# A change to a kernel

A Trainium2 kernel in raw Bass. Each change is traced through the code before it is run; then its result is given, and at the end why.

## The inputs

From the reference program:

~~~python
D_MODEL = 1024
BATCH = 1
SEQ = 256
DEPTH = 2
D_FF = 2816
N_EVEN = (DEPTH + 1) // 2
N_ODD = DEPTH // 2
N_ADA = 9
EPS = 1e-6
NEG_INF = -1e30
Q_BLOCK = 128
CONV_WIDTH = 512
CONV_GROUPS = 8
CONV_TAPS = 3
MLA_HEADS = 8
MLA_NOPE = 64
MLA_ROPE = 32
MLA_V = 64
Q_LORA = 256
KV_LORA = 128
ROPE_THETA = 10000.0
HY_IN = 3 * CONV_WIDTH + Q_LORA + KV_LORA + MLA_ROPE
HY_MIX = CONV_WIDTH + MLA_HEADS * MLA_V
NSA_HEADS = 16
NSA_KV_HEADS = 2
NSA_GROUP = NSA_HEADS // NSA_KV_HEADS
NSA_DK = 64
CMP_BLOCK = 32
CMP_STRIDE = 16
CMP_HID = 128
SLC_BLOCK = 64
N_SEL = 8
WINDOW = 512
FORCE_SCORE = 1e4
NSA_KV_W = 2 * NSA_KV_HEADS * NSA_DK
NSA_IN = NSA_HEADS * NSA_DK + 3 * NSA_KV_W + 3 * NSA_HEADS
N_MIXERS = 2
CONV_WIDTH_2 = 31
N_HEADS = 8
HEAD_DIM = 64
QK_WIDTH = N_HEADS * 2 * HEAD_DIM
V_WIDTH = N_HEADS * 2 * HEAD_DIM
RMS_EPS = 1e-6
SUBLN_EPS = 1e-5
LN_EPS = 1e-5
N_CONV_LAYERS = (DEPTH + 1) // 2
N_ATTN_LAYERS = DEPTH // 2
_drawn_inputs = setup_inputs
def setup_inputs(seed=0):
    out = dict(first_inputs(seed))
    for name, value in second_inputs(seed + 1).items():
        if name != "x":
            out[name + "_2"] = value
    return out
def setup_inputs(seed=0):
    import zlib
    import numpy as np
    out = dict(_drawn_inputs(seed))
    spreads = {}
    factors = {'norm_g': 3.615,
     'hy_q_norm': 8.0,
     'hy_kv_norm': 8.0,
     'nsa_cmp_pe': 21.264,
     'nsa_gate_b': 23.262,
     'attn_lambda_q1_2': 6.694,
     'attn_lambda_q2_2': 3.944,
     'conv_b_pw1_2': 2.667,
     'conv_ln_b_2': 2.809}
    for name, (base, spread) in spreads.items():
        noise = np.random.default_rng([zlib.crc32(name.encode()), seed]).standard_normal(out[name].shape)
        drawn = base * np.exp(spread * noise) if base else spread * noise
        out[name] = __import__('jax').numpy.asarray(drawn.astype(out[name].dtype))
    for name, factor in factors.items():
        out[name] = (out[name] * factor).astype(out[name].dtype)
    return out
~~~

## The kernel

This version passes the check below. Parts that the changes do not touch are left out, as marked.

~~~python
import math
from contextlib import ExitStack
import numpy as np
import concourse.bass as bass
from concourse import mybir
F32 = mybir.dt.float32
F32R = mybir.dt.float32r
BF16 = mybir.dt.bfloat16
I32 = mybir.dt.int32
ALU = mybir.AluOpType
ACT = mybir.ActivationFunctionType
AXX = mybir.AxisListType.X
P = 128
T = 256
TT = T // P
# ... lines 16 to 33 left out
    at = 0
# ... lines 35 to 44 left out
CON = {"ident": 0, "causal": 128, "dist": 256, "cmp": 768, "row_ok": 798, "inv": 800, "sign": 801}
NCON = 802
NCMP = (T - 32) // 16 + 1
SLOPES = [2.0 ** (-8.0 * (h + 1.0) / 8) for h in range(8)]
def constants():
# ... lines 50 to 53 left out
    for t in range(TT):
# ... lines 55 to 63 left out
    def take(self, name, n=1):
        v = self.get(name, 0)
        self[name] = v + n
        return v
def program(nc, x_in, pos_in, vec_in, con_in, ada_in, stream_in, out):
    ctx = ExitStack()
    with ctx:
        def sb(name, shape, dt=F32):
            return ctx.enter_context(nc.sbuf_tensor(name, shape, dt))
        def ps(name, shape):
            return ctx.enter_context(nc.psum_tensor(name, shape, F32))
        def sem(name):
            return ctx.enter_context(nc.semaphore(name))
        raw = [sb(f"raw{s}", [P, SLAB]) for s in range(3)]
        hi = [sb(f"hi{s}", [P, SLAB], F32R) for s in range(3)]
        lo = [sb(f"lo{s}", [P, SLAB], F32R) for s in range(3)]
        ada_raw = sb("ada_raw", [P, 2, 2 * SLAB])
        ada_acc = sb("ada_acc", [P, PAIR * P])
        x = sb("x", [P, KD, T])
        hf = sb("hf", [P, KD, T])
        h_hi = sb("h_hi", [P, KD, T], F32R)
        h_lo = sb("h_lo", [P, KD, T], F32R)
        silu = sb("silu", [P, 2 * T])
        gf = sb("gf", [P, 2 * T])
        g_hi = sb("g_hi", [P, 2 * T], F32R)
# ... lines 89 to 96 stand in the diff
        gain = sb("gain", [P, KD])
        gate = sb("gate", [P, KD])
        ident = sb("ident", [P, P])
        ones = {n: sb(f"ones{n}", [P, P]) for n in (1024, 256, 128)}
        one = sb("one", [P, 2])
        ident_b = sb("ident_b", [P, P], BF16)
        causal_b = sb("causal_b", [P, P], BF16)
        dist_b = sb("dist_b", [P, TT, T], BF16)
        cmp_b = sb("cmp_b", [P, TT, NCMP], BF16)
        slope_b = sb("slope_b", [P, 8, P], BF16)
        zero_b = sb("zero_b", [P, 512], BF16)
        small = sb("small", [P, 208])
        pe_hi = sb("pe_hi", [P, 64], F32R)
        pe_lo = sb("pe_lo", [P, 64], F32R)
        hid = sb("hid", [P, 2, 2 * NCMP])
        hid_b = sb("hid_b", [P, 2])
        qT = sb("qT", [P, KD, T])
        kT = sb("kT", [P, KD, T])
        vt = sb("vt", [P, TT, D])
        ot = sb("ot", [P, TT, D])
        pr = sb("pr", [P, 3, 2 * T])
        pT = sb("pT", [P, 2, 2 * T])
        nmax = sb("nmax", [P, 4, 4])
        sums = sb("sums", [P, 2, 8])
        rec = sb("rec", [P, 8])
        gates = sb("gates", [P, TT, 48])
        Y = ps("Y", [P, KD, T])
# ... lines 124 to 129 stand in the diff
        pos_loaded = sem("pos_loaded")
        raw_in = [sem(f"raw_in{s}") for s in range(3)]
        hi_done = [sem(f"hi_done{s}") for s in range(3)]
        lo_done = [sem(f"lo_done{s}") for s in range(3)]
        used = [sem(f"used{s}") for s in range(3)]
        ada_in_ = [sem(f"ada_in{s}") for s in range(2)]
        ada_mac = sem("ada_mac")
        ada_cols = sem("ada_cols")
        ada_mod = sem("ada_mod")
        act_ready = sem("act_ready")
        const_ready = sem("const_ready")
# ... lines 141 to 146 stand in the diff
        silu_done = sem("silu_done")
        gf_done = sem("gf_done")
        ghi_done = sem("ghi_done")
        glo_done = sem("glo_done")
        dve_link = sem("dve_link")
        act_link = sem("act_link")
        stored = sem("stored")
        rope_in = sem("rope_in")
        rope_ready = sem("rope_ready")
        res_ready = sem("res_ready")
        read_act = sem("read_act")
        read_dve = sem("read_dve")
        u_copied = sem("u_copied")
        cu_done = sem("cu_done")
        yc_done = sem("yc_done")
        lat_u = sem("lat_u")
        lat_hi = sem("lat_hi")
# ... lines 164 to 181 left out
        cen_ready = sem("cen_ready")
# ... lines 183 to 198 left out
        for n in range(6):
# ... lines 200 to 202 left out
            plan.append(("add", n))
        plan.append(("final",))
        for n in range(6):
# ... lines 206 to 208 left out
            plan.append(("add", 6 + n))
        plan.append(("end",))
        NSLAB = sum({"ffn": 3 * NSTEP, "hybrid": 14, "nsa": 16, "conformer": 12, "diff": 16}.get(kind, 0)
                    for kind, *_ in plan)
# ... lines 213 to 218 left out
        def out_bank(bt):
            return M if bt % 2 == 0 else N
# ... lines 221 to 226 left out
        def mla_groups():
            gs = []
            for t in range(TT):
                for h in range(0, 8, 2):
                    nk = (t + 1) * P
                    gs.append(dict(
                        units=[(qT[0:96, h + u, t * P:(t + 1) * P], kT[0:96, h + u, 0:nk],
                                [(t * P, ident_b[:, :], causal_b[:, :])]) for u in range(2)],
                        nk=nk, room=T, tiles=t + 1, batch=t, scale=1.0, sums=h,
# ... lines 236 to 238 left out
        def nsa_groups():
            gs, bt = [], 0
            for t in range(TT):
                for g in range(2):
                    for branch in range(3):
                        if branch == 0:
                            for h in range(0, 8, 4):
                                us = []
                                for u in range(4):
                                    head = g * 8 + h + u
                                    us.append((qT[:, head // 2, t * P:(t + 1) * P],
# ... lines 250 to 254 left out
                        else:
                            nk = (t + 1) * P
                            for h in range(0, 8, 2):
                                us = []
                                for u in range(2):
                                    head = g * 8 + h + u
                                    us.append((qT[:, head // 2, t * P:(t + 1) * P],
# ... lines 262 to 269 left out
        def diff_groups():
            gs = []
            for t in range(TT):
                for h in range(8):
                    gs.append(dict(
                        units=[(qT[:, h, t * P:(t + 1) * P], kz[:, h, m, :],
                                [(0, slope_b[:, h, :], dist_b[:, t, :])]) for m in range(2)],
                        nk=T, room=T, tiles=TT, batch=t * 4 + h // 2, sums=(h % 2) * 2,
                        pv=[(((h % 2) * 2 + m) * P, [vt[:, j, h * P:(h + 1) * P] for j in range(TT)])
# ... lines 279 to 283 left out
        def _(sp):
# ... lines 285 to 293 left out
            def load_ada(buf, q, done):
                if done is not None:
                    sp.wait_ge(ada_mac, done)
                sp.dma_start(ada_raw[:, buf, :], ada_in[bass.ds(q, 1), :, :].rearrange("a p n -> (a p) n")
                             ).then_inc(ada_in_[buf], 16)
            def begin():
# ... lines 300 to 303 left out
                sp.dma_start(hf[:, :, :].rearrange("p k t -> p (k t)")[:, 0:NCON], con_in).then_inc(con_loaded, 16)
                sp.dma_start(qT[:, 0, :].bitcast(I32), pos_in.partition_broadcast(P)).then_inc(pos_loaded, 16)
                load_ada(0, 2, KD)
                load_ada(1, 3, 2 * KD)
            def ffn(f):
# ... lines 309 to 315 left out
                def step(i, ada):
                    for r, (slot, n) in enumerate(ring):
# ... lines 318 to 320 left out
                def steps(lo_i, hi_i, ada):
                    with sp.Fori(lo_i, hi_i) as i:
                        step(i, ada)
                first = 1
                if j0 < 3:
                    step(1, n_ada > 0)
# ... lines 327 to 334 left out
            def mixer(n):
                for _ in range(n):
# ... lines 337 to 348 left out
            steps = {"begin": begin, "ffn": ffn, "hybrid": hybrid, "nsa": lambda: mixer(16),
                     "conformer": lambda: mixer(12), "diff": lambda: mixer(16), "end": end,
                     "add": lambda n: c.take("x_new", KD), "final": lambda: c.take("x_new", KD)}
# ... lines 352 to 355 left out
        def _(pe):
            c = Count()
            def slab():
                j = c.take("slab")
                pe.wait_ge(lo_done[j % 3], j // 3 + 1)
                return hi[j % 3], lo[j % 3], used[j % 3]
            def cols(q):
                pe.wait_ge(ada_mac, q * KD + KD)
                for j in range(PAIR):
                    mm = nc.tensor.matmul(M[:, j:j + 1], ada_acc[:, j * P:(j + 1) * P], one[:, 0:1],
                                          start=True, stop=True)
                mm.then_inc(ada_cols, 1)
            def begin():
                pe.wait_ge(const_ready, 1)
                for q in range(4):
                    cols(q)
            def stat(n_chunks, ones_, base=0):
# ... lines 373 to 383 stand in the diff
                pe.wait_ge(h_ready, c["h"] - KD + k + 1)
            def up(first, ab, slot):
                for cc in range(2):
                    for k in range(KD):
                        if first and cc == 0:
                            wait_h(k)
                        at = k * 2 * P + cc * P
                        mm = mm3(AB[:, ab, cc * T:(cc + 1) * T], hi[slot][:, at:at + P], lo[slot][:, at:at + P],
                                 h_hi[:, k, :], h_lo[:, k, :], k == 0, k == KD - 1)
                mm.then_inc(used[slot], 1)
            def down(slot, t_hi=g_hi, t_lo=g_lo):
                for n in range(KD):
                    for cc in range(2):
                        at = cc * D + n * P
                        mm = mm3(Y[:, n, :], hi[slot][:, at:at + P], lo[slot][:, at:at + P],
                                 t_hi[:, cc * T:(cc + 1) * T], t_lo[:, cc * T:(cc + 1) * T], False, False,
                                 skip_group_check=True)
                mm.then_inc(used[slot], 1)
            def ffn(f):
# ... lines 403 to 408 left out
                for b in range(4):
                    nc.tensor.matmul(Y[:, 2 * b:2 * b + 2, :].rearrange("p k t -> p (k t)"), zero_b[:, 0:P],
                                     zero_b[:, :], start=True, stop=False, skip_group_check=True)
# ... lines 412 to 435 left out
            def add(n):
                if n >= 6:
                    stat(KD, ones[1024])
            def final():
                stat(KD, ones[1024])
# ... lines 441 to 455 left out
            def features(outs, first=False):
                w_hi, w_lo, done = slab()
                for cc in range(2):
                    for k in range(KD):
# ... lines 460 to 462 left out
                        mm = mm3(outs[cc], w_hi[:, at:at + P], w_lo[:, at:at + P], h_hi[:, k, :], h_lo[:, k, :],
                                 k == 0, k == KD - 1)
                return mm.then_inc(done, 1)
            def tokens(outs, n):
                w_hi, w_lo, done = slab()
                for t in range(TT):
                    for k in range(KD):
                        mm = mm3(outs[t], h_hi[:, k, t * P:(t + 1) * P], h_lo[:, k, t * P:(t + 1) * P],
                                 w_hi[:, k * 2 * P:k * 2 * P + n], w_lo[:, k * 2 * P:k * 2 * P + n],
                                 k == 0, k == KD - 1)
                return mm.then_inc(done, 1)
# ... lines 474 to 477 left out
            def turn(n_chunks):
                for m in range(n_chunks // 2):
                    bank = result((h_ready, c["h"] + KD - n_chunks + 2 * m + 2))
                    for cc in range(2):
                        for t in range(TT):
                            at = (2 * m + cc) * P
                            mm = nc.tensor.transpose(bank[:, cc * T + t * P:cc * T + (t + 1) * P],
                                                     ot[:, t, at:at + P], ident[:, :])
                    mm.then_inc(turned, 1)
            def attention(groups, beside=None):
                g0 = c.take("grp", len(groups))
                b0 = c.take("batch", groups[-1]["batch"] + 1)
                def scores(g):
# ... lines 491 to 493 left out
                    for u, (q_ap, k_ap, bias) in enumerate(gr["units"]):
                        out_ = score_bank(G)[:, u * gr["room"]:u * gr["room"] + gr["nk"]]
                        nc.tensor.matmul(out_, q_ap, k_ap, start=True, stop=not bias)
                        for i, (b_at, l_ap, r_ap) in enumerate(bias):
                            mm = nc.tensor.matmul(out_[:, b_at:b_at + r_ap.shape[-1]], l_ap, r_ap, start=False,
                                                  stop=(i == len(bias) - 1))
                    mm.then_inc(s_ready, 1)
                def transposes(g):
# ... lines 502 to 506 left out
                    for u in range(len(gr["units"])):
                        for t in range(gr["tiles"]):
                            at = u * gr["room"] + t * P
                            mm = nc.tensor.transpose(turn_bank(G)[:, n * P:(n + 1) * P], pr[:, G % 3, at:at + P],
                                                     ident[:, :])
                            n += 1
                    mm.then_inc(t_ready, 1)
                def values(g):
# ... lines 515 to 520 left out
                    for out_at, vs in gr["pv"]:
                        out_ = out_bank(bt)[:, out_at:out_at + vs[0].shape[-1]]
                        for t, v_ap in enumerate(vs):
                            rows_ = v_ap.shape[0]
                            mm = nc.tensor.matmul(out_, pT[0:rows_, G % 2, n * P:(n + 1) * P], v_ap, start=(t == 0),
                                                  stop=(t == len(vs) - 1))
                            n += 1
                    mm.then_inc(pv_done, 1)
                for s_ in range(len(groups) + 2):
                    if s_ < len(groups):
                        scores(s_)
                    if beside and s_ in beside:
                        beside[s_]()
                    if 1 <= s_ <= len(groups):
                        transposes(s_ - 1)
                    if s_ >= 2:
                        values(s_ - 2)
            def hybrid():
                q0, n_ada = ADA_MIX
                features(halves(result("a")), first=True)
# ... lines 541 to 547 stand in the diff
                for q in range(q0, q0 + n_ada):
                    cols(q)
                w_hi, w_lo, done = slab()
                pe.wait_ge(lat_ready, 2)
                for h in range(0, 8, 2):
                    outs = halves(result("a", "d"))
                    for cc in range(2):
                        for r in range(2):
                            at = r * D + (h + cc) * P
                            mm = mm3(outs[cc], w_hi[:, at:at + P], w_lo[:, at:at + P], g_hi[:, r * T:(r + 1) * T],
                                     g_lo[:, r * T:(r + 1) * T], r == 0, r == 1)
                    mm.then_inc(res_ready if h < 6 else done, 1)
                w_hi, w_lo, done = slab()
                for h in range(0, 8, 2):
                    outs = halves(result("a"))
                    for cc in range(2):
                        at = (h + cc) * P
                        mm = mm3(outs[cc], w_hi[:, at:at + P], w_lo[:, at:at + P], z_hi[:, 0:T], z_lo[:, 0:T],
                                 True, True)
                    mm.then_inc(res_ready, 1)
                for t in range(TT):
                    bank = result("d")
                    vh, vl = (s_[:, 0:8 * P].rearrange("p (h n) -> p h n", h=8)[:, :, 64:128] for s_ in (w_hi, w_lo))
                    mm = mm3(bank, z_hi[:, t * P:(t + 1) * P], z_lo[:, t * P:(t + 1) * P], vh, vl, True, True)
                    mm.then_inc(res_ready if t == 0 else done, 1)
# ... lines 573 to 579 left out
            def nsa():
# ... lines 581 to 589 left out
                for kv in range(2):
                    w_hi, w_lo, done = slab()
# ... lines 592 to 594 left out
                    for n, (r_hi, r_lo) in enumerate((
# ... lines 596 to 598 left out
                        for j in range(16):
# ... lines 600 to 605 left out
                            mm = mm3(out_, w_hi[:, j * P:(j + 1) * P], w_lo[:, j * P:(j + 1) * P], a, b_,
                                     j == 0, j == 15)
                    mm.then_inc(done, 1)
# ... lines 609 to 613 left out
                for g in range(2):
                    mm = nc.tensor.matmul(bank[0:NCMP, g * 64:(g + 1) * 64],
                                          hid[:, 1, :].rearrange("p (n g) -> p g n", g=2)[:, g, :],
                                          v("cmp_w2v", 0, 64), start=True, stop=True)
                mm.then_inc(res_ready, 1)
# ... lines 619 to 623 left out
            def conformer():
                for j in range(8):
                    features(halves(result("c")), first=(j == 0))
                for k in range(KD):
                    pe.wait_ge(dw_done, k + 1)
                    mm = nc.tensor.matmul(N[:, 0:T], ones[1024][:, :], qT[:, k, :], start=(k == 0), stop=(k == KD - 1))
                mm.then_inc(mean_ready, 1)
                stat(KD, ones[1024])
                out_product()
            def diff():
# ... lines 634 to 643 left out
                pe.wait_ge(ot_ready, TT)
                turn(8)
                out_product()
            steps = {"begin": begin, "norm": norm, "ffn": ffn, "add": add, "final": final, "hybrid": hybrid, "nsa": nsa,
# ... lines 648 to 652 left out
        def _(act):
            c = Count()
            def link(ins):
                act_n = c.take("link") + 1
                ins.then_inc(act_link, 1)
                act.wait_ge(act_link, act_n)
# ... lines 659 to 669 left out
            def ahead():
                n = min(2, NSLAB - c["slab"])
                for _ in range(n):
                    next_slab()
                c["ahead"] = n
            def begin():
# ... lines 676 to 678 left out
                nc.scalar.activation(sin_, qT[:, 1, :], ACT.Sin, scale=small[:, 3:4])
                nc.scalar.activation(cos_, qT[:, 3, :], ACT.Sin).then_inc(rope_ready, 1)
            def norm(n):
# ... lines 682 to 684 left out
                for k in range(KD):
# ... lines 686 to 691 left out
                    nc.scalar.activation(hf[:, k, :], x[:, k, :], ACT.Square).then_inc(sq_ready, 1)
                for k in range(KD):
                    act.wait_ge(u_ready, u0 + k + 1)
                    if n < 6:
                        nc.scalar.activation(h_hi[:, k, :], hf[:, k, :], ACT.Identity,
                                             bias=modv(n // 3, 3 * (n % 3), k)).then_inc(hh_ready, 1)
                    else:
                        nc.scalar.activation(h_hi[:, k, :], hf[:, k, :], ACT.Copy).then_inc(hh_ready, 1)
            def g_split(g, to=g_hi):
                act.wait_ge(gf_done, g + 1)
                nc.scalar.activation(to[:, :], gf[:, :], ACT.Copy).then_inc(ghi_done, 1)
            def ffn(f):
# ... lines 704 to 709 left out
                def step(i):
# ... lines 711 to 718 left out
                if j0 < 3:
                    step(1)
                    first = 2
                with act.Fori(first, NSTEP) as i:
                    step(i)
# ... lines 724 to 729 left out
            def add(n):
                c.take("x_new", KD)
                if n >= 6:
# ... lines 733 to 735 left out
                    for k in range(KD):
                        bias = v("b_pw2", k) if n == 7 else 0.0
                        nc.scalar.activation(hf[:, k, :], Y[:, k, :], ACT.Square, bias=bias).then_inc(sq_ready, 1)
            def final():
                s0 = c.take("sq", KD)
                for k in range(KD):
                    act.wait_ge(x_new, c["x_new"] - KD + k + 1)
                    nc.scalar.activation(hf[:, k, :], x[:, k, :], ACT.Square).then_inc(sq_ready, 1)
                c.take("x_new", KD)
            def start_mixer():
                c["base"] = c["slab"] - c["ahead"]
            def ready(j):
                j += c["base"]
# ... lines 749 to 760 left out
            def attention(groups, beside=None):
                g0 = c.take("grp", len(groups))
                b0 = c.take("batch", groups[-1]["batch"] + 1)
                for s_, gr in enumerate(groups):
# ... lines 765 to 778 left out
            def turn(n_chunks, gain_=None, first=0):
                for m in range(n_chunks // 2):
                    bk = bank()
                    act.wait_ge(turned, c.take("turned") + 1)
                    for cc in range(2):
                        k = first + 2 * m + cc
                        scale = 1.0 if gain_ is None else gain_
                        nc.scalar.activation(h_hi[:, k, :], halves(bk)[cc], ACT.Copy, scale=scale
                                             ).then_inc(hh_ready, 1)
            def hybrid():
# ... lines 789 to 792 left out
                for n, (to, k1) in enumerate(((0, 2), (2, 1))):
# ... lines 794 to 797 left out
                    for k in range(k1):
                        nc.scalar.activation(hf[:, to + k, :], vt[:, n, k * T:(k + 1) * T], ACT.Square
# ... lines 800 to 804 left out
                for k in range(2):
                    act.wait_ge(lat_u, k + 1)
                    nc.scalar.activation(g_hi[:, k * T:(k + 1) * T], gf[:, k * T:(k + 1) * T], ACT.Copy
                                         ).then_inc(lat_hi, 1)
                act.wait_ge(lat_u, 3)
                nc.scalar.activation(z_hi[:, 0:T], hf[:, 3, :], ACT.Copy).then_inc(lat_hi, 1)
# ... lines 811 to 816 left out
                for n, j in enumerate((2, 3, 4)):
                    copy_u(n, j)
                    next_slab()
                for h in range(0, 8, 2):
                    passing() if h < 6 else ready(5)
                    read(nc.scalar.activation(qT[0:64, h:h + 2, :].rearrange("p h t -> p (h t)"), bank()[0:64, :],
# ... lines 823 to 838 left out
                for k in range(4):
                    nc.scalar.activation(h_hi[:, k, :], hf[:, 4 + k, :], ACT.Copy).then_inc(hh_ready, 1)
# ... lines 841 to 843 left out
            def nsa():
# ... lines 845 to 847 left out
                for j in range(4):
                    ready(j)
                    read(nc.scalar.activation(qT[:, 2 * j:2 * j + 2, :].rearrange("p k t -> p (k t)"), bank(), ACT.Copy,
                                         scale=0.125))
# ... lines 852 to 893 left out
            def conformer():
# ... lines 895 to 905 left out
                for k in range(KD):
                    act.wait_ge(cen_ready, k + 1)
                    nc.scalar.activation(hf[:, k, :], qT[:, k, :], ACT.Square).then_inc(sq_ready, 1)
                operand()
                for k in range(KD + 1):
                    if k < KD:
                        act.wait_ge(ln_u, k + 1)
                        nc.scalar.activation(kT[:, k, :], hf[:, k, :], ACT.Silu, bias=v("ln_b", k)).then_inc(ln_silu, 1)
# ... lines 914 to 918 left out
            def diff():
# ... lines 920 to 922 left out
                for j in range(4):
                    ready(j)
                    read(nc.scalar.activation(qT[:, 2 * j:2 * j + 2, :].rearrange("p k t -> p (k t)"), bank(), ACT.Copy,
                                         scale=0.125))
# ... lines 927 to 935 left out
                for j in range(8, 12):
                    ready(j)
                    at = (j - 8) * 2 * P
                    read(nc.scalar.activation(vt[:, :, at:at + 2 * P], bank().rearrange("p (a b) -> p a b", a=TT), ACT.Copy))
                    next_slab()
                passing()
                nc.scalar.activation(small[:, 6:8], bank()[:, 0:2], ACT.Exp, scale=float(P)).then_inc(lam_exp, 1)
# ... lines 943 to 947 left out
            steps = {"begin": begin, "norm": norm, "ffn": ffn, "add": add, "final": final, "hybrid": hybrid, "nsa": nsa,
# ... lines 949 to 953 left out
        def _(dve):
            c = Count()
            def link(ins):
                n = c.take("link") + 1
                ins.then_inc(dve_link, 1)
                dve.wait_ge(dve_link, n)
            def split(slot, n):
                dve.wait_ge(hi_done[slot], n + 1)
                nc.vector.tensor_tensor(lo[slot][:, :], raw[slot][:, :], hi[slot][:, :].bitcast(F32),
                                        ALU.subtract).then_inc(lo_done[slot], 1)
# ... lines 964 to 969 left out
            def ahead():
                n = min(2, NSLAB - c["slab"])
                for _ in range(n):
                    next_slab()
                c["ahead"] = n
            def mac(buf, q, n):
# ... lines 976 to 978 left out
                for k in range(1, KD):
                    dve.wait_ge(ada_mac, q * KD + k)
                    nc.vector.scalar_tensor_tensor(ada_acc[:, :], w[:, k, :], cact[:, k:k + 1], ada_acc[:, :],
                                                   ALU.mult, ALU.add).then_inc(ada_mac, 1)
            def mod_out(q):
# ... lines 984 to 986 left out
                nc.vector.tensor_tensor(mod[:, bass.ds(at, PAIR)], M[:, 0:PAIR], b, ALU.add).then_inc(ada_mod, 1)
            def begin():
# ... lines 989 to 995 left out
                for q in range(4):
                    mac(q % 2, q, q // 2)
                    mod_out(q)
                    if q == 0:
                        dve.wait_ge(con_loaded, 16)
                        con = hf[:, :, :].rearrange("p k t -> p (k t)")
                        nc.vector.tensor_copy(ident[:, :], con[:, 0:P])
                        nc.vector.tensor_copy(ident_b[:, :], con[:, 0:P])
                        nc.vector.tensor_copy(causal_b[:, :], con[:, CON["causal"]:CON["causal"] + P])
                        nc.vector.tensor_copy(dist_b[:, :, :].rearrange("p a b -> p (a b)"),
                                              con[:, CON["dist"]:CON["dist"] + TT * T])
                        nc.vector.tensor_copy(cmp_b[:, :, :].rearrange("p a b -> p (a b)"),
                                              con[:, CON["cmp"]:CON["cmp"] + TT * NCMP])
# ... lines 1009 to 1013 left out
                c["ada1"] = 2
                c["ada0"] = 2
            def rope_angles():
                pi = math.pi
                big = 1.5 * 2.0 ** 23
                c1 = 6.28125
                c2 = 2 * pi - c1
                ang, turns, cos_in = qT[:, 1, :], qT[:, 2, :], qT[:, 3, :]
                dve.wait_ge(pos_loaded, 16)
                dve.wait_ge(const_ready, 2)
                link(nc.vector.tensor_copy(ang, qT[:, 0, :].bitcast(I32)))
                link(nc.vector.tensor_scalar(ang, ang, small[:, 2:3], None, ALU.mult))
                link(nc.vector.tensor_scalar(turns, ang, 1 / (2 * pi), big, ALU.mult, ALU.add))
                link(nc.vector.tensor_scalar(turns, turns, -big, None, ALU.add))
                link(nc.vector.scalar_tensor_tensor(ang, turns, -c1, ang, ALU.mult, ALU.add))
                link(nc.vector.scalar_tensor_tensor(ang, turns, -c2, ang, ALU.mult, ALU.add))
                top = float(np.nextafter(np.float32(pi), np.float32(0)))
# ... lines 1031 to 1049 stand in the diff
                    dve.wait_ge(ada_mod, c["mod"])
                    link(nc.vector.scalar_tensor_tensor(gain[:, :], modv(l, 3 * j + 1, 0, KD), 1.0,
                                                        v("norm_g", n * KD, KD), ALU.add, ALU.mult))
                    g = gain[:, :]
                else:
                    l, j = divmod(n - 6, 3)
                    g = v("mix_pre", l * KD, KD) if j == 1 else v("ffn_pre", (2 * l + j // 2) * KD, KD)
                rstd_of(EPS)
                u0 = c.take("u", KD)
                hh0 = c.take("hh", KD)
                c.take("h", KD)
                for k in range(KD + 1):
                    if k < KD:
                        nc.vector.scalar_tensor_tensor(hf[:, k, :], x[:, k, :], g[:, k:k + 1], rstd[:, :],
                                                       ALU.mult, ALU.mult).then_inc(u_ready, 1)
                    if k:
                        j = k - 1
                        dve.wait_ge(hh_ready, hh0 + k)
                        if n < 6:
                            ins = nc.vector.scalar_tensor_tensor(
                                h_lo[:, j, :], hf[:, j, :], modv(n // 3, 3 * (n % 3), j),
                                h_hi[:, j, :].bitcast(F32), ALU.add, ALU.subtract)
                        else:
                            ins = nc.vector.tensor_tensor(h_lo[:, j, :], hf[:, j, :], h_hi[:, j, :].bitcast(F32),
                                                          ALU.subtract)
                        ins.then_inc(h_ready, 1)
            def gate_mul(g, last_gf=True):
# ... lines 1077 to 1079 left out
                nc.vector.tensor_tensor(gf[:, :], silu[:, :], AB[:, B, :], ALU.mult).then_inc(gf_done, 1)
            def gate_lo(g, to_hi=g_hi, to_lo=g_lo):
                dve.wait_ge(ghi_done, g + 1)
                nc.vector.tensor_tensor(to_lo[:, :], gf[:, :], to_hi[:, :].bitcast(F32), ALU.subtract
# ... lines 1084 to 1119 left out
            def add(n):
                c.take("x_new", KD)
                half = 0.5 if n % 3 != 1 else 1.0
                if n < 6:
                    dve.wait_ge(ada_mod, c["mod"])
# ... lines 1125 to 1129 left out
                if n < 6:
                    j = c["slab"] - c["ahead"] - 1
                    dve.wait_ge(used[j % 3], j // 3 + 1)
                    for k in range(KD):
                        nc.vector.scalar_tensor_tensor(x[:, k, :], Y[:, k, :], gate[:, k:k + 1], x[:, k, :],
                                                       ALU.mult, ALU.add).then_inc(x_new, 1)
                    return
                rstd_of(EPS)
                for k in range(KD + 1):
                    if k < KD:
                        bias = v("b_pw2", k) if n == 7 else 0.0
                        ins = nc.vector.scalar_tensor_tensor(hf[:, k, :], Y[:, k, :], bias, rstd[:, :],
                                                             ALU.add, ALU.mult)
                        ins.then_inc(dve_link, 1)
                        c.take("link")
                    if k:
                        dve.wait_ge(dve_link, c["link"] - (1 if k < KD else 0))
                        nc.vector.scalar_tensor_tensor(x[:, k - 1, :], hf[:, k - 1, :], gate[:, k - 1:k],
                                                       x[:, k - 1, :], ALU.mult, ALU.add).then_inc(x_new, 1)
            def final():
                c.take("x_new", KD)
                rstd_of(EPS)
                for k in range(KD):
                    nc.vector.scalar_tensor_tensor(x[:, k, :], x[:, k, :], v("final_g", k), rstd[:, :],
                                                   ALU.mult, ALU.mult).then_inc(x_new, 1)
            def start_mixer():
                c["base"] = c["slab"] - c["ahead"]
            def ready(j):
                j += c["base"]
# ... lines 1159 to 1163 left out
            def halves(bank_):
                return [bank_[:, 0:T], bank_[:, T:2 * T]]
            def reciprocals(bt, n):
                link(nc.vector.tensor_scalar(rec[:, 0:n], sums[:, bt % 2, 0:n], 1e-20, None, ALU.max))
                link(nc.vector.reciprocal(rec[:, 0:n], rec[:, 0:n]))
# ... lines 1169 to 1195 left out
            def turn(n_chunks, gain_=None, first=0):
                for m in range(n_chunks // 2):
                    bk = bank()
                    dve.wait_ge(hh_ready, c["hh"] - KD + first + 2 * m + 2)
                    for cc in range(2):
                        k = first + 2 * m + cc
                        if gain_ is None:
                            ins = nc.vector.tensor_tensor(h_lo[:, k, :], halves(bk)[cc], h_hi[:, k, :].bitcast(F32),
                                                          ALU.subtract)
                        else:
                            ins = nc.vector.scalar_tensor_tensor(h_lo[:, k, :], halves(bk)[cc], gain_,
                                                                 h_hi[:, k, :].bitcast(F32), ALU.mult, ALU.subtract)
                        ins.then_inc(h_ready, 1)
            def hybrid():
# ... lines 1210 to 1215 left out
                rstd_of(EPS, scale=float(96 ** -0.5))
                for k in range(2):
                    nc.vector.scalar_tensor_tensor(gf[:, k * T:(k + 1) * T], vt[:, 0, k * T:(k + 1) * T],
                                                   v("q_norm", k), rstd[:, :], ALU.mult, ALU.mult).then_inc(lat_u, 1)
                dve.wait_ge(lat_hi, 2)
                nc.vector.tensor_tensor(g_lo[:, :], gf[:, :], g_hi[:, :].bitcast(F32), ALU.subtract
                                        ).then_inc(lat_ready, 1)
                rstd_of(EPS)
                nc.vector.scalar_tensor_tensor(hf[:, 3, :], vt[:, 1, 0:T], v("kv_norm"), rstd[:, :], ALU.mult,
                                               ALU.mult).then_inc(lat_u, 1)
                dve.wait_ge(rope_ready, 1)
                kr = vt[:, 1, T:2 * T]
                nc.vector.tensor_tensor(gf[64:96, 0:T], kr[96:128, :], sin_[96:128, :], ALU.mult)
                link(nc.vector.tensor_tensor(hf[64:96, 1, :], kr[64:96, :], cos_[64:96, :], ALU.mult))
                link(nc.vector.tensor_tensor(hf[64:96, 1, :], hf[64:96, 1, :], gf[64:96, 0:T], ALU.add))
                nc.vector.tensor_copy(kT[64:96, :, :], hf[64:96, 1, :].unsqueeze(1).to_broadcast([32, 8, T]))
                dve.wait_ge(lat_hi, 3)
                nc.vector.tensor_tensor(z_lo[:, 0:T], hf[:, 3, :], z_hi[:, 0:T].bitcast(F32), ALU.subtract
                                        ).then_inc(lat_ready, 1)
                next_slab()
                def conv(n):
# ... lines 1237 to 1240 left out
                    y = hf[:, 4 + n, :]
                    link(nc.vector.tensor_scalar(y, cu[:, n, 0:T], v("hy_conv", n), None, ALU.mult))
                    for tap in (1, 2):
                        link(nc.vector.scalar_tensor_tensor(y, cu[:, n, tap:tap + T], v("hy_conv", tap * 4 + n), y,
                                                            ALU.mult, ALU.add))
# ... lines 1246 to 1253 left out
                s2, c2 = (a.unsqueeze(1).to_broadcast([32, 2, T]) for a in (sin_[96:128, :], cos_[64:96, :]))
                for h in range(0, 8, 2):
                    passing() if h < 6 else ready(5)
                    bk = bank().rearrange("p (h t) -> p h t", h=2)
                    g3 = gf[64:96, :].rearrange("p (h t) -> p h t", h=2)
                    nc.vector.tensor_tensor(g3, bk[96:128, :, :], s2, ALU.mult)
                    nc.vector.tensor_tensor(qT[64:96, h:h + 2, :], bk[64:96, :, :], c2, ALU.mult
                                            ).then_inc(read_dve, 1)
                    dve.wait_ge(read_dve, c.take("read_d") + 1)
                    link(nc.vector.tensor_tensor(qT[64:96, h:h + 2, :], qT[64:96, h:h + 2, :], g3, ALU.add))
# ... lines 1264 to 1266 left out
                for t in range(TT):
# ... lines 1268 to 1271 left out
                def batch(t, bt):
                    reciprocals(bt, 8)
                    nc.vector.tensor_tensor(ot[:, t, 0:512].rearrange("p (h n) -> p h n", h=8),
                                            out_bank(bt)[:, :].rearrange("p (h n) -> p h n", h=8),
                                            rec[:, 0:8].unsqueeze(2).to_broadcast([P, 8, 64]), ALU.mult
                                            ).then_inc(o_read, 1)
                def gate_b(m, j):
                    def run():
                        ready(j)
                        y = hf[:, 4 + 2 * m:6 + 2 * m, :].rearrange("p k t -> p (k t)")
# ... lines 1282 to 1284 left out
                def last():
                    next_slab()
                attention(mla_groups(), batch, {0: lambda: conv(3), 1: gate_b(0, 8), 2: gate_b(1, 9), 3: last})
                hh0 = c.take("hh", KD)
                c.take("h", KD)
                for k in range(4):
                    dve.wait_ge(hh_ready, hh0 + k + 1)
                    nc.vector.tensor_tensor(h_lo[:, k, :], hf[:, 4 + k, :], h_hi[:, k, :].bitcast(F32), ALU.subtract
# ... lines 1293 to 1296 left out
            def nsa():
# ... lines 1298 to 1304 left out
                for kv in range(2):
# ... lines 1306 to 1309 left out
                    nc.vector.tensor_tensor(l3[0:64, :, 0:T - 1], b3[0:64, :, 0:T - 1],
                                            h3[0:64, :, 0:T - 1].bitcast(F32), ALU.subtract)
                    nc.vector.tensor_tensor(l3[64:128, :, 0:T - 1], b3[64:128, :, 1:T],
                                            h3[64:128, :, 0:T - 1].bitcast(F32), ALU.subtract).then_inc(cmp_in, 1)
# ... lines 1314 to 1318 left out
                nc.vector.tensor_copy(vt[:, :, 0:2 * P], bank().rearrange("p (a b) -> p a b", a=TT)
# ... lines 1320 to 1322 left out
                nc.vector.tensor_tensor(gates[:, :, :], bank()[:, 0:96].rearrange("p (a b) -> p a b", a=TT),
                                        v("gate_b", 0, 48).unsqueeze(1).to_broadcast([P, TT, 48]), ALU.add
                                        ).then_inc(gate_in, 1)
                dve.wait_ge(cmp_hi, 3)
                nc.vector.tensor_tensor(pe_lo[:, :], v("pe", 0, 64), pe_hi[:, :].bitcast(F32), ALU.subtract
# ... lines 1328 to 1334 left out
                def batch(b_, bt):
# ... lines 1336 to 1339 left out
                    if branch == 0:
                        link(nc.vector.scalar_tensor_tensor(rec[:, 0:8], rec[:, 0:8], small[:, t:t + 1], gs,
                                                            ALU.mult, ALU.mult))
                    else:
                        link(nc.vector.tensor_tensor(rec[:, 0:8], rec[:, 0:8], gs, ALU.mult))
                    o = ot[:, t, g * 512:(g + 1) * 512]
                    to = o if branch == 0 else gf[:, :]
                    ins = nc.vector.tensor_tensor(to.rearrange("p (h n) -> p h n", h=8),
                                                  out_bank(bt)[:, :].rearrange("p (h n) -> p h n", h=8),
                                                  rec[:, 0:8].unsqueeze(2).to_broadcast([P, 8, 64]), ALU.mult)
                    if branch:
                        link(ins)
                        ins = nc.vector.tensor_tensor(o, o, gf[:, :], ALU.add)
# ... lines 1353 to 1360 left out
            def conformer():
# ... lines 1362 to 1366 left out
                def taps(j):
                    for tap in range(31):
                        for k in (j, j + 1):
                            src = upad[:, k, tap:tap + T]
                            n = c.take("link") if tap < 30 else c["link"]
                            if tap == 0:
                                ins = nc.vector.tensor_scalar(qT[:, k, :], src, v("w_dw", k), v("b_dw", k), ALU.mult,
                                                              ALU.add)
                            else:
                                dve.wait_ge(dve_link, n - 1 if tap < 30 else c["link"] - 1 + (k - j))
                                ins = nc.vector.scalar_tensor_tensor(qT[:, k, :], src, v("w_dw", tap * KD + k),
                                                                     qT[:, k, :], ALU.mult, ALU.add)
                            ins.then_inc(dve_link if tap < 30 else dw_done, 1)
                for j in range(8):
                    dve.wait_ge(u_copied, c.take("cu") + 1)
                    nc.vector.scalar_tensor_tensor(upad[:, j, 15:15 + T], bank()[:, 0:T], v("b_pw1", j),
                                                   silu[:, (j % 2) * T:(j % 2 + 1) * T], ALU.add, ALU.mult
                                                   ).then_inc(cu_done, 1)
                    next_slab()
                    if j % 2:
# ... lines 1387 to 1395 stand in the diff
                for k in range(KD):
                    nc.vector.scalar_tensor_tensor(hf[:, k, :], qT[:, k, :], v("ln_g", k), rstd[:, :], ALU.mult,
                                                   ALU.mult).then_inc(ln_u, 1)
                for k in range(KD):
                    dve.wait_ge(hh_ready, hh0 + k + 1)
                    nc.vector.tensor_tensor(h_lo[:, k, :], kT[:, k, :], h_hi[:, k, :].bitcast(F32), ALU.subtract
                                            ).then_inc(h_ready, 1)
                next_slab()
                ahead()
            def diff():
                start_mixer()
                nc.vector.memset(kz[0:64, :, 1, :], 0.0)
                nc.vector.memset(kz[64:128, :, 0, :], 0.0).then_inc(kt_zeroed, 1)
                nc.vector.tensor_tensor(small[:, 4:6], v("lam", 0, 2), v("lam", 2, 2), ALU.mult).then_inc(lam_in, 1)
                link(nc.vector.tensor_scalar(gain[:, 0:1], v("subln"), 1.0 - LAMBDA_INIT, None, ALU.mult))
                for j in range(15):
                    next_slab()
                c.take("res", 13)
                dve.wait_ge(lam_exp, 1)
                c.take("passing")
                link(nc.vector.tensor_scalar(small[:, 204:205], small[:, 7:8], small[:, 6:7], -LAMBDA_INIT,
                                             ALU.subtract, ALU.add))
                def batch(b_, bt):
                    t, hp = divmod(b_, 4)
                    reciprocals(bt, 4)
                    link(nc.vector.tensor_scalar(rec[:, 1:4:2], rec[:, 1:4:2], small[:, 204:205], None, ALU.mult))
                    g4 = gf[:, :].rearrange("p (h n) -> p h n", h=4)
                    link(nc.vector.tensor_tensor(g4, out_bank(bt)[:, :].rearrange("p (h n) -> p h n", h=4),
                                                 rec[:, 0:4].unsqueeze(2).to_broadcast([P, 4, P]), ALU.mult))
                    nc.vector.tensor_tensor(ot[:, t, hp * 2 * P:(hp + 1) * 2 * P].rearrange("p (h n) -> p h n", h=2),
                                            g4[:, 0:4:2, :], g4[:, 1:4:2, :], ALU.add).then_inc(o_read, 1)
                    dve.wait_ge(o_read, bt + 1)
                attention(diff_groups(), batch)
                for t in range(TT):
                    sq = hf[:, 4 * t:4 * t + 4, :].rearrange("p k t -> p (k t)")
                    o = ot[:, t, :]
# ... lines 1432 to 1438 stand in the diff
                c.take("hh", KD)
                c.take("h", KD)
                turn(8, gain_=gain[:, 0:1])
                next_slab()
                ahead()
            c["mod"] = 4
            steps = {"begin": begin, "norm": norm, "ffn": ffn, "add": add, "final": final, "hybrid": hybrid, "nsa": nsa,
                     "conformer": conformer, "diff": diff}
            for kind, *a in plan:
                if kind in steps:
                    steps[kind](*a)
def chunks_(a):
    a = np.ascontiguousarray(a).reshape(-1, P)
    return a.T
def slab_of(*cols):
    a = np.concatenate(cols, axis=1)
# ... lines 1455 to 1517 left out
def vectors(i):
# ... lines 1519 to 1533 left out
    for name, (_, n) in VEC.items():
# ... lines 1535 to 1558 left out
~~~

## The check

Each version is built for the chip and then run in the instruction-level simulator with its race detector on. The run must end, and the outputs must be finite and agree with the reference within bounds. A version can fail by a data race, a semaphore race, a deadlock, NaN or inf, wrong values, a read of memory that it has not written, or a refusal by the build. The simulator fills memory that was never written with NaN and refuses most reads of bytes that still belong to an earlier tile.

## Change 1, to the kernel above

~~~diff
--- before.py
+++ after.py
@@ -89,8 +89,8 @@
         g_lo = sb("g_lo", [P, 2 * T], F32R)
         z_hi = sb("z_hi", [P, 2 * T], F32R)
         z_lo = sb("z_lo", [P, 2 * T], F32R)
-        rstd = sb("rstd", [P, T])
-        var = sb("var", [P, T])
+        root = sb("root", [P, TT])
+        var = sb("var", [P, 8])
         vec = sb("vec", [P, NVEC])
         cact = sb("cact", [P, 8])
         mod = sb("mod", [P, 2 * NADA * KD])
@@ -124,6 +124,7 @@
         AB = ps("AB", [P, 2, 512])
         M = ps("M", [P, 512])
         N = ps("N", [P, 512])
+        rstd = N[:, T:2 * T]
         x_loaded = sem("x_loaded")
         vec_loaded = sem("vec_loaded")
         con_loaded = sem("con_loaded")
@@ -141,6 +142,8 @@
         x_new = sem("x_new")
         sq_ready = sem("sq_ready")
         stat_ready = sem("stat_ready")
+        root_ready = sem("root_ready")
+        rstd_ready = sem("rstd_ready")
         u_ready = sem("u_ready")
         hh_ready = sem("hh_ready")
         h_ready = sem("h_ready")
@@ -373,11 +376,18 @@
                 s0 = c.take("sq", n_chunks)
                 for k in range(n_chunks):
                     pe.wait_ge(sq_ready, s0 + k + 1)
-                    mm = nc.tensor.matmul(N[:, 0:T], ones_[:, :], hf[:, base + k, :], start=(k == 0),
-                                          stop=(k == n_chunks - 1))
+                    for t in range(TT):
+                        mm = nc.tensor.matmul(M[:, t:t + 1], hf[:, base + k, t * P:(t + 1) * P], ones_[:, 0:1],
+                                              start=(k == 0), stop=(k == n_chunks - 1), skip_group_check=True)
                 mm.then_inc(stat_ready, 1)
-                c.take("stat")
+                pe.wait_ge(root_ready, c.take("stat") + 1)
+                for t in range(TT):
+                    mm = nc.tensor.matmul(rstd[:, t * P:(t + 1) * P], root[:, t:t + 1].to_broadcast([P, P]),
+                                          ident[:, :], start=True, stop=True)
+                mm.then_inc(rstd_ready, 1)
             def norm(n):
+                if n == 0:
+                    pe.wait_ge(ada_mod, 4)
                 stat(KD, ones[1024])
                 c.take("h", KD)
             def wait_h(k):
@@ -541,7 +551,7 @@
                 features(halves(result("a")))
                 features(halves(result("c")))
                 stat(2, ones[256])
-                pe.wait_ge(lat_u, 1)
+                pe.wait_ge(lat_u, 2)
                 stat(1, ones[128], 2)
                 features(halves(result("c")))
                 features(halves(result("c")))
@@ -1031,19 +1041,24 @@
                 link(nc.vector.tensor_scalar(ang, ang, top, -top, ALU.min, ALU.max))
                 link(nc.vector.scalar_tensor_tensor(cos_in, ang, -1.0, ang, ALU.mult, ALU.max))
                 nc.vector.tensor_scalar(cos_in, cos_in, -1.0, pi / 2, ALU.mult, ALU.add).then_inc(rope_in, 1)
-            def rsqrt(y, value, t):
+            def rsqrt(y, value, t, done=None):
                 link(nc.vector.tensor_scalar(y.bitcast(I32), value.bitcast(I32), -0.5, float(0x5f3759df),
                                              ALU.mult, ALU.add))
-                for _ in range(3):
+                for step in range(3):
                     link(nc.vector.tensor_tensor(t, value, y, ALU.mult))
                     link(nc.vector.scalar_tensor_tensor(t, t, -0.5, y, ALU.mult, ALU.mult))
-                    link(nc.vector.scalar_tensor_tensor(y, t, 1.5, y, ALU.add, ALU.mult))
+                    last = nc.vector.scalar_tensor_tensor(y, t, 1.5, y, ALU.add, ALU.mult)
+                    if step == 2 and done is not None:
+                        last.then_inc(done, 1)
+                    else:
+                        link(last)
             def rstd_of(eps, scale=None):
                 dve.wait_ge(stat_ready, c.take("stat") + 1)
-                link(nc.vector.tensor_scalar(var[:, :], N[:, 0:T], eps, None, ALU.add))
-                rsqrt(rstd[:, :], var[:, :], gf[:, 0:T])
+                link(nc.vector.tensor_scalar(var[:, 0:TT], M[:, 0:TT], eps, None, ALU.add))
+                rsqrt(root[:, :], var[:, 0:TT], var[:, TT:2 * TT], root_ready if scale is None else None)
                 if scale is not None:
-                    link(nc.vector.tensor_scalar(rstd[:, :], rstd[:, :], scale, None, ALU.mult))
+                    nc.vector.tensor_scalar(root[:, :], root[:, :], scale, None, ALU.mult).then_inc(root_ready, 1)
+                dve.wait_ge(rstd_ready, c["stat"])
             def norm(n):
                 if n < 6:
                     l, j = divmod(n, 3)
@@ -1387,9 +1402,10 @@
                         dve.wait_ge(cu_done, c["cu"])
                         taps(j - 1)
                 dve.wait_ge(mean_ready, 1)
-                link(nc.vector.tensor_copy(rstd[:, :], N[:, 0:T]))
+                mu = gf[:, 0:T]
+                link(nc.vector.tensor_copy(mu, N[:, 0:T]))
                 for k in range(KD):
-                    nc.vector.tensor_tensor(qT[:, k, :], qT[:, k, :], rstd[:, :], ALU.subtract).then_inc(cen_ready, 1)
+                    nc.vector.tensor_tensor(qT[:, k, :], qT[:, k, :], mu, ALU.subtract).then_inc(cen_ready, 1)
                 rstd_of(1e-5)
                 hh0 = c.take("hh", KD)
                 c.take("h", KD)
@@ -1432,7 +1448,7 @@
                     link(nc.vector.tensor_tensor(sq, o, o, ALU.mult))
                     link(nc.vector.tensor_reduce(rec[:, 0:8], sq.rearrange("p (h n) -> p h n", h=8), AXX, ALU.add))
                     link(nc.vector.tensor_scalar(var[:, 0:8], rec[:, 0:8], 1.0 / P, 1e-5, ALU.mult, ALU.add))
-                    rsqrt(rec[:, 0:8], var[:, 0:8], gf[:, 0:8])
+                    rsqrt(rec[:, 0:8], var[:, :], gf[:, 0:8])
                     nc.vector.tensor_tensor(o.rearrange("p (h n) -> p h n", h=8), o.rearrange("p (h n) -> p h n", h=8),
                                             rec[:, 0:8].unsqueeze(2).to_broadcast([P, 8, P]), ALU.mult
                                             ).then_inc(ot_ready, 1)
~~~

### Trace

1. The hunks, in order.
   - `rstd` and `var` [P, T] in SBUF go. `root` [P, 2] and `var` [P, 8] come in.
   - `rstd` becomes `N[:, T:2 * T]`, the upper 1 KiB of PSUM bank N.
   - Semaphores `root_ready` and `rstd_ready` are added.
   - `stat` on PE now writes `M[:, 0:2]`, token sums as columns. It then waits for `root_ready` and broadcasts `root` into `rstd`. `norm(0)` waits `ada_mod` 4.
   - The hybrid waits `lat_u` 2 instead of 1.
   - `rsqrt` gets `done`, and `rstd_of` works on 2 columns and waits `rstd_ready`.
   - The conformer mean goes to `gf[:, 0:T]`.
   - The diff sub-norm passes `var[:, :]`, which is [P, 8].

2. Shapes and producers. `hf[:, base + k, t*P:(t+1)*P]` is the stationary operand [128, 128], and `ones_[:, 0:1]` is the moving operand. Column t of M therefore gets, for token m, the sum over partitions of the squares times the ones value. `root[:, t:t+1].to_broadcast([P, P])` against `ident` gives out[m, n] = root[n], so `rstd` has its old layout. `ident` is written at q == 0 in the DVE `begin`. PE waits for `ada_mod` 4, which follows that copy in DVE order. `root` is written by `rsqrt` before `root_ready`. All names have a writer.

3. Handshake values. The first `stat` on PE increments `stat_ready` to 1 and waits `root_ready` 1. DVE waits `stat_ready` 1, adds eps, and runs three Newton steps. In step 2 `last` increments `root_ready` when `scale` is None. With `scale` set, `done` is None, so the last step is linked and the scaling instruction increments `root_ready` instead. That is one increment per `stat` in both cases. DVE then waits `rstd_ready` at `c["stat"]`, which is 1, and PE posts it after its two matmuls. The n-th call matches n on both sides. No cycle appears here.

4. Is M free when `stat` writes it? `cols(q)` writes `M[:, 0:PAIR]`, and DVE reads it in `mod_out`. For `norm(0)` the new `pe.wait_ge(ada_mod, 4)` closes this. Later, DVE's `add(n)` for n < 6 waits `ada_mod` at `c["mod"]` before it produces `x_new`. ACT squares after `x_new`, and PE waits `sq_ready`. In the hybrid, `cols` comes after both stats, and DVE's read of M was finished before `root_ready`. This is ordered.

5. Is `rstd` in N overwritten under a reader? In the hybrid, DVE reads the first `rstd` for two `lat_u` increments. PE waits `lat_u` 2 before the second `stat`. In the conformer, DVE copies N into `mu` with a link, `cen_ready` follows, ACT squares, and only then does the new `stat` run. `rsqrt` in `rstd_of` no longer uses `gf`, so `mu` keeps its bytes. The routing of `result` banks is left out, so nothing is taken from it.

6. Could the hybrid hang now that PE stops inside `stat`? After the first stat, DVE needs only `rstd_ready` 3, and then writes `lat_u` 1 and 2. DVE's `lat_hi` 2 comes from ACT after `lat_u` 2. The second `stat` needs DVE's `rstd_of(EPS)`, which needs neither later PE work nor `lat_u` 3. The printed lines show no cycle.

7. Does accumulation in M work with two columns in one bank? The flags are `start=(k == 0)` for both t, with `skip_group_check=True`. By the Trainium skill's PSUM page, the first matmul of a group clears the written bits of the whole 2 KiB bank in the quadrants written. It does not clear only its own columns. All 128 partitions are written, so all four quadrants are cleared. By hand for KD = 8:
   - k=0, t=0, start: bits cleared, M[:, 0] = s0(chunk 0), bit of column 0 set.
   - k=0, t=1, start: bits of the bank cleared, column 0 included. M[:, 1] = s1(chunk 0), bit of column 1 set.
   - k=1, t=0, no start: the bit of column 0 is clear, so the value is overwritten with s0(chunk 1). Chunk 0 is lost.
   - k=1, t=1: the bit of column 1 is set, so it adds.
   - k=4: both columns add.
   - k=7: column 0 holds chunks 1..7 and column 1 holds chunks 0..7.

   The group check is switched off for these matmuls, so it does not speak up.

8. Size of the error. For tokens 0..127 the mean square lacks chunk 0, about 1/8 of it. `rstd` is then too large by about sqrt(8/7), or 7 percent. In the hybrid's `stat(2, ones[256])` about half is lost, a factor near 1.41. `stat(1, ...)` has one chunk and is right. `final` uses `stat(KD, ones[1024])` and scales x directly, so half the tokens of x come out of it about 7 percent too large even if everything before were right. The remaining sum is positive, so no NaN arises.

9. Operands of the moved `rstd`. In `norm` the other tensor input is `x` in SBUF, which is fine. In `add(n)` for n >= 6, `scalar_tensor_tensor(hf[:, k, :], Y[:, k, :], bias, rstd[:, :], ...)` now has Y and `rstd` both in PSUM. The Trainium skill's PSUM page says a VectorE instruction may take at most one tensor input from PSUM; the second is read as zeros with no error. On the chip that would drop every post-normed branch, another wrong value. The printed lines do not show whether the build refuses it.

10. The rest. `var[:, :]` is [P, 8] and matches `rec[:, 0:8]` in diff. `root` is overwritten by the next `rstd_of` only after `rstd_ready`, by which time PE has read it.

11. Weighing. The cleared bits in step 7 are certain on every schedule, from the first `norm` on. The two PSUM inputs in step 9 point the same way, with a smaller chance of a refusal at build. The waits hold where they are printed. The forecast is finite but wrong values.

Verdict before the run: it gives wrong values (chance of passing: 3 in 100).

### Result

The version was refused by the build.

~~~text
AssertionError: scalar_tensor_tensor: in0 and in1 cannot both be in PSUM; an instruction reads at most one non-scalar input from PSUM (copy one to SBUF first)
  line 1572, in kernel: program(nc, *args, out)
  line 963, in program: @block.vector
  line 1465, in _: steps[kind](*a)
  line 1156, in add: ins = nc.vector.scalar_tensor_tensor(hf[:, k, :], Y[:, k, :], bias, rstd[:, :],
~~~

## Trying a fix

Step 9 found it: the message's in0 is `Y[:, k, :]` and its in1 is `rstd[:, :]`, both PSUM, in `add`. One operand must reach SBUF; a linked copy of `rstd` into `gf[:, 0:T]` supplies it. Step 7's lost chunks are mended by finishing each column before the next.

~~~diff
--- before.py
+++ after.py
@@ -375,9 +375,10 @@
             def stat(n_chunks, ones_, base=0):
                 s0 = c.take("sq", n_chunks)
-                for k in range(n_chunks):
-                    pe.wait_ge(sq_ready, s0 + k + 1)
-                    for t in range(TT):
+                for t in range(TT):
+                    for k in range(n_chunks):
+                        if t == 0:
+                            pe.wait_ge(sq_ready, s0 + k + 1)
                         mm = nc.tensor.matmul(M[:, t:t + 1], hf[:, base + k, t * P:(t + 1) * P], ones_[:, 0:1],
-                                              start=(k == 0), stop=(k == n_chunks - 1), skip_group_check=True)
+                                              start=(k == 0), stop=(k == n_chunks - 1))
                 mm.then_inc(stat_ready, 1)
                 pe.wait_ge(root_ready, c.take("stat") + 1)
@@ -1151,8 +1152,9 @@
                     return
                 rstd_of(EPS)
+                link(nc.vector.tensor_copy(gf[:, 0:T], rstd[:, :]))
                 for k in range(KD + 1):
                     if k < KD:
                         bias = v("b_pw2", k) if n == 7 else 0.0
-                        ins = nc.vector.scalar_tensor_tensor(hf[:, k, :], Y[:, k, :], bias, rstd[:, :],
+                        ins = nc.vector.scalar_tensor_tensor(hf[:, k, :], Y[:, k, :], bias, gf[:, 0:T],
                                                              ALU.add, ALU.mult)
                         ins.then_inc(dve_link, 1)
~~~

The instruction in `add` now reads only `Y` from PSUM, and the copy's link keeps the wait counts right. The kernel before the change used the same `gf` columns as scratch at this point, so they should be free. Each sum in M now finishes before the next start clears the bits. The remaining risk is a conflict over M or the upper half of N in the left-out `result` and ffn lines; passing is likelier than not. Chance of passing: 80 in 100.

The patched version passed the check.

The pass confirms the two mends together: `add` no longer gives the builder two PSUM inputs, and the waits and values hold; the patched version was not run on a chip. The patch cures the fault and keeps `rstd` in N. It gives up an overlap: column 1's matmuls start only once every chunk's square is in. No run tested the reordered sums alone.

## Why change 1 failed

A VectorE instruction may take at most one tensor input from PSUM, by the Trainium skill's page on PSUM, and the builder asserts the same rule while it emits the instruction. Before the change the call in `add(n)` for n >= 6 was legal because `rstd` was `sb("rstd", [P, T])`, an SBUF tensor. The alias changed its memory without touching the call.

On a chip. The build refuses this version, so no program exists and nothing reaches a chip.

The trace in hindsight. Step 9 found the line and the rule, but left open whether the build refuses it, and step 11 gave a refusal "a smaller chance". The check lists "a refusal by the build" among the failures, and both memories are fixed at emission: `Y = ps("Y", [P, KD, T])` and `rstd = N[:, T:2 * T]`. A refusal comes before any value exists, so it had to rank first.

Step 7's fault follows from the zero-region rule of the PSUM page, but no run showed it, since the only version that had it was never built. The patched version lacks it: all chunks of one column are summed before the next column's first matmul, without `skip_group_check=True`. The handshakes of steps 3, 5 and 6 agree with the printed lines and with the pass.

To carry over. When a change moves a buffer from SBUF to PSUM under the same name, check every untouched VectorE instruction that reads it for a second PSUM tensor input. Rank such a static operand breach as a build refusal, ahead of any wrong value.
